# Four-layer transformer with recurrent, sparse, latent and sliding-window mixers and modulation

A Trainium2 kernel in raw Bass, and a series of changes to it. Each change is traced through the code, then its result is given.

The kernel keeps the residual stream in `Hh`, with 512 main columns and 256 further columns that first hold the conditioning vectors (`CB`) and later the context `ctxT`. Python code appends operations to one list per engine (`pe`, `dve`, `act`, `pool`, `sp`); each counted operation adds 1 to its engine's semaphore, and `wait` puts a `wait_ge` in front of the operation that needs a token. Weights arrive as slabs through four `RAW` buffers; those of the linear layers are split into high and low parts and feed matmuls into three `lin` PSUM slots. `mod_step` runs 96 times on dve between the linear layers, filling one `MOD` column pair per call from `CB`; step 95 then queues the DMA that replaces `CB` by `ctxT`. `Norm` sums squares on act and pool as each residual tile is finished, and `apply_norm` writes the scaled, split input of the next layer.

## The inputs

The reference program's inputs, by name, type and shape:

~~~text
x: float32 [1, 512, 1024]
a_norm: float32 [1, 1024]
a_w_in: float32 [1, 1024, 2048]
a_conv_w: float32 [1, 4, 1024]
a_conv_b: float32 [1, 1024]
a_gate_w: float32 [1, 2, 8, 128, 128]
a_gate_b: float32 [1, 2, 1024]
a_lambda: float32 [1, 1024]
a_w_out: float32 [1, 1024, 1024]
kv_norm: float32 [1024]
kv_w: float32 [1024, 1536]
k_norm: float32 [3, 64]
cmp_pos: float32 [2, 32, 64]
cmp_w1: float32 [2, 2048, 256]
cmp_b1: float32 [2, 256]
cmp_w2: float32 [2, 256, 64]
cmp_b2: float32 [2, 64]
b_norm: float32 [1, 1024]
b_w_in: float32 [1, 1024, 1072]
b_gate_b: float32 [1, 48]
q_norm: float32 [1, 64]
b_w_out: float32 [1, 1024, 1024]
f_norm: float32 [2, 1024]
f_w_in: float32 [2, 1024, 5632]
f_w_out: float32 [2, 2816, 1024]
c_2: float32 [1, 1024]
ctx_2: float32 [1, 256, 1024]
c_ctx_2: float32 [1024]
mod_w_2: float32 [2, 1024, 6144]
mod_b_2: float32 [2, 6144]
even_w_in_2: float32 [1, 1024, 1952]
mla_q_norm_2: float32 [1, 256]
mla_kv_norm_2: float32 [1, 128]
mla_w_q_up_2: float32 [1, 256, 768]
mla_w_uk_2: float32 [1, 8, 128, 64]
mla_w_uv_2: float32 [1, 8, 128, 64]
na_rel_bias_2: float32 [1, 8, 15, 31]
even_w_out_2: float32 [1, 1024, 1024]
odd_w_in_2: float32 [1, 1024, 1280]
swa_sinks_2: float32 [1, 16]
odd_w_out_2: float32 [1, 1024, 1024]
ffn_w_gate_up_2: float32 [2, 1024, 5632]
ffn_w_down_2: float32 [2, 2816, 1024]
final_norm_2: float32 [1024]
~~~

## The kernel

This version passes the check below. Parts that the changes do not touch are left out, as marked.

~~~python
import numpy as np
import concourse.bass as bass
from concourse import mybir
from contextlib import ExitStack
F32 = mybir.dt.float32
F32R = mybir.dt.float32r
ALU = mybir.AluOpType
ACT = mybir.ActivationFunctionType
AX = mybir.AxisListType
NEG = -1e30
KB = 1024
def columns(widths):
    at, out = 0, {}
    for name, n in widths:
        out[name] = (at, n)
        at += n
    return out, at
CONST, CONST_N = columns([
    ("ident", 128), ("ones", 128), ("blk", 128), ("r64", 128), ("r32a", 128), ("r64a", 128),
    ("causal", 128), ("band", 128), ("namask", 64), ("cos1", 512), ("sin1", 512),
    ("cosc", 32), ("sinc", 32), ("cmask", 128), ("valid", 1), ("eps", 1),
    ("cosm", 512), ("sinm", 512), ("coss", 512), ("sins", 512)])
VEC, VEC_N = columns([
# ... lines 24 to 28 left out
    def activation(self, *a, **k):
        return lambda e: e.activation(*a, **k)
    def tensor_tensor(self, *a, **k):
        return lambda e: e.tensor_tensor(*a, **k)
    def scalar_tensor_tensor(self, *a, **k):
        return lambda e: e.scalar_tensor_tensor(*a, **k)
    def tensor_scalar(self, *a, **k):
        return lambda e: e.tensor_scalar(*a, **k)
    def tensor_copy(self, *a, **k):
        return lambda e: e.tensor_copy(*a, **k)
    def memset(self, *a, **k):
        return lambda e: e.memset(*a, **k)
    def reciprocal(self, *a, **k):
        return lambda e: e.reciprocal(*a, **k)
    def tensor_reduce(self, *a, **k):
        return lambda e: e.tensor_reduce(*a, **k)
    def tensor_tensor_reduce(self, *a, **k):
        return lambda e: e.tensor_tensor_reduce(*a, **k)
    def tensor_tensor_scan(self, *a, **k):
        return lambda e: e.tensor_tensor_scan(*a, **k)
    def matmul(self, *a, **k):
        return lambda e: e.matmul(*a, **k)
    def transpose(self, *a, **k):
        return lambda e: e.transpose(*a, **k)
    def preload_act_table_set(self, *a, **k):
        return lambda e: e.preload_act_table_set(*a, **k)
LATER = Later()
class Engine:
    def __init__(self, name, sem):
        self.name, self.sem, self.n, self.ops, self.seen = name, sem, 0, [], {}
    def wait(self, *tokens):
        for t in tokens:
            if t is None:
                continue
            if isinstance(t, list):
                self.wait(*t)
                continue
            sem, value = t
            if self.seen.get(id(sem), 0) < value:
                self.seen[id(sem)] = value
                self.ops.append(lambda e, sem=sem, value=value: e.wait_ge(sem, value))
    def do(self, fn, *after, inc=True):
        self.wait(*after)
        op = fn(LATER)
        if not inc:
            self.ops.append(op)
            return None
        self.n += 1
        self.ops.append(lambda e: op(e).then_inc(self.sem, 1))
        return (self.sem, self.n)
    def dma(self, dst, src, sem):
        self.ops.append(lambda e: e.dma_start(dst, src).then_inc(sem, 16))
    def last(self):
        return (self.sem, self.n) if self.n else None
    def emit(self, e):
        for op in self.ops:
            op(e)
class Buffer:
    def __init__(self, ap):
        self.ap, self.free, self.held = ap, [], False
class Ring:
    def __init__(self, aps):
        self.bufs, self.at = [Buffer(a) for a in aps], 0
    def take(self):
        for _ in self.bufs:
            b = self.bufs[self.at % len(self.bufs)]
            self.at += 1
            if not b.held:
                break
        assert not b.held
        b.held = True
        return b
def release(b, *tokens):
    b.free, b.held = list(tokens), False
class Slab:
    pass
def program(nc, W, consts, vecs, xT, ctxT, relb, cond, outT, order):
    found = []
    ctx = ExitStack()
    with ctx:
        base = 16512
        top = [base]
        def at(name, off, shape, dt=F32):
            return nc.alloc_sbuf_tensor_at(name, shape, dt, offset=off)
        def new(name, shape, dt=F32):
# ... lines 114 to 118 left out
            return at(name, off, shape, dt)
        Hh = new("H", [128, 8, 768])
        CON = new("CON", [128, CONST_N])
        VECS = new("VECS", [128, VEC_N])
        NR, NS, AHEAD = 4, 4, 3
        RAW = new("RAW", [128, NR, 1024])
        WH = new("WH", [128, NS, 1024], F32R)
        WL = new("WL", [128, NS, 1024], F32R)
# ... lines 127 to 130 left out
        MOD = new("MOD", [128, 96, 2])
        SM = new("SM", [128, 120])
        KCH, KCL = new("KCH", [128, 4, 32], F32R), new("KCL", [128, 4, 32], F32R)
        IDR, CAUR = new("IDR", [128, 128], F32R), new("CAUR", [128, 128], F32R)
        assert top[0] <= 229344, top[0]
        UH, UL = at("UH", U0, [128, 8, 768], F32R), at("UL", U0 + 24 * KB, [128, 8, 768], F32R)
        UH5, UL5 = at("UH5", U0, [128, 8, 512], F32R), at("UL5", U0 + 16 * KB, [128, 8, 512], F32R)
        HH, HL = at("HH", V0, [128, 8, 768], F32R), at("HL", V0 + 24 * KB, [128, 8, 768], F32R)
        HH5, HL5 = at("HH5", V0, [128, 8, 512], F32R), at("HL5", V0 + 16 * KB, [128, 8, 512], F32R)
        TMP = at("TMP", T0, [128, 4, 768])
        ACC = at("ACC", T0 + 12 * KB, [128, 768])
        RS = at("RS", T0 + 15 * KB, [128, 768])
        PS = ctx.enter_context(nc.psum_tensor("PS", [128, 4096], F32))
        sems = {n: ctx.enter_context(nc.semaphore("s_" + n)) for n in ("pe", "dve", "act", "pool", "in", "vec", "out", "sh")}
        s_x = [ctx.enter_context(nc.semaphore(f"s_x{i}")) for i in range(8)]
        s_raw = [ctx.enter_context(nc.semaphore(f"s_raw{i}")) for i in range(NR)]
        s_rb = [ctx.enter_context(nc.semaphore(f"s_rb{i}")) for i in range(2)]
        pe, dve, act, pool = (Engine(n, sems[n]) for n in ("pe", "dve", "act", "pool"))
        sp = Engine("sp", None)
        lin = Ring([PS[:, 1024 * i:1024 * i + 1024] for i in range(3)])
        aux = Ring([PS[:, 3072 + 512 * i:3584 + 512 * i] for i in range(2)])
        tmps = Ring([TMP[:, i, :] for i in range(4)])
        def con(name, a=0, b=None):
            o, n = CONST[name]
            return CON[:, o + a:o + (n if b is None else b)]
        def vec(name, a=0, b=None):
            o, n = VEC[name]
            return VECS[:, o + a:o + (a + 1 if b is None else b)]
        def everyone():
            return [e.last() for e in (pe, dve, act, pool)]
        def barrier():
            t = everyone()
            for e in (pe, dve, act, pool):
                e.wait(t)
            sp_wait[0] = t
        sp_wait = [[]]
        sp.dma(VECS[:, :], vecs, sems["vec"])
        TV = (sems["vec"], 16)
        for kt in range(8):
            sp.dma(Hh[:, kt, 0:512], xT[:, kt, :], s_x[kt])
        TIN = (sems["in"], 16)
        raws = [Buffer(RAW[:, i, :]) for i in range(NR)]
        splits = [Buffer(None) for _ in range(NS)]
        raw_n, slabs, state = [0] * NR, {}, {"dma": 0, "raw": 0, "split": 0, "use": 0, "nsplit": 0}
        def issue_dma():
            j = state["dma"]
            if order is None or j >= len(order):
                return
            name, idx, width, split = order[j]
            free = [k for k in range(state["raw"], state["raw"] + NR) if not raws[k % NR].held]
            if not free:
                return
            r = free[0] % NR
            state["raw"] = r + 1
            raws[r].held = True
            s = Slab()
            s.raw, s.r, s.width, s.split = raws[r].ap, r, width, split
            sp.wait(raws[r].free)
            raw_n[r] += 16
            src = W[name][idx, :, 0:width]
            dst = RAW[:, r, 0:width]
            sp.dma(dst, src, s_raw[r])
            s.loaded = (s_raw[r], raw_n[r])
            slabs[j] = s
            state["dma"] += 1
        def issue_split(j):
            s = slabs[j]
# ... lines 198 to 200 left out
            state["nsplit"] += 1
            assert not splits[k].held
            splits[k].held = True
            s.k = k
# ... lines 205 to 211 left out
        def slab(name, idx, width=1024, split=True):
            j = state["use"]
            state["use"] += 1
            found.append((name, idx, width, split))
            if order is None:
                s = Slab()
                s.raw, s.hi, s.lo, s.loaded, s.ready = RAW[:, 0, :], WH[:, 0, :], WL[:, 0, :], None, []
                return s
            assert order[j] == (name, idx, width, split)
            while state["split"] < min(j + AHEAD + 1, len(order)):
                if order[state["split"]][3] and splits[state["nsplit"] % NS].held:
                    break
                while state["dma"] <= state["split"]:
                    before = state["dma"]
                    issue_dma()
                    if state["dma"] == before:
                        break
                if state["dma"] <= state["split"]:
                    break
                issue_split(state["split"])
                state["split"] += 1
            assert state["split"] > j
            return slabs[j]
        def done(s, token):
            if order is None:
                return
            if s.split:
                release(splits[s.k], token)
            else:
                release(raws[s.r], token)
                issue_dma()
        if order is not None:
            for _ in range(NR):
                issue_dma()
        sp.dma(CON[:, :], consts, sems["in"])
        sp.dma(Hh[:, :, 512:768], cond, sems["sh"])
        def mm(out, l, r, start, stop, *after, inc=False):
            return pe.do(lambda e: e.matmul(out, l, r, start=start, stop=stop), *after, inc=inc)
        def mm3(out, wh, wl, xh, xl, start, stop, inc=False):
            mm(out, wh, xh, start, False)
            mm(out, wh, xl, False, False)
            return mm(out, wl, xh, False, stop, inc=inc)
        def linear(name, idx, K, X, ready, ranges):
            s = slab(name, idx, K * 128)
            slot = lin.take()
            pe.wait(s.ready, slot.free)
            t = None
            for kt in range(K):
                pe.wait(ready[kt])
                for a, b in ranges:
                    w = slice(kt * 128, kt * 128 + 128)
                    t = mm3(slot.ap[:, a:b], s.hi[:, w], s.lo[:, w], X[0](kt, a, b), X[1](kt, a, b),
                            kt == 0, kt == K - 1, inc=kt == K - 1 and b == ranges[-1][1])
            done(s, t)
            return slot, t
        def linear_many(tiles, K, X, ready, ranges):
            ss = [(slab(name, idx, K * 128), lin.take()) for name, idx in tiles]
            ts = [None] * len(ss)
            for kt in range(K):
                pe.wait(ready[kt])
                w = slice(kt * 128, kt * 128 + 128)
                for i, (s, slot) in enumerate(ss):
                    if kt == 0:
                        pe.wait(s.ready, slot.free)
                    for a, b in ranges:
                        ts[i] = mm3(slot.ap[:, a:b], s.hi[:, w], s.lo[:, w], X[0](kt, a, b), X[1](kt, a, b),
                                    kt == 0, kt == K - 1, inc=kt == K - 1 and b == ranges[-1][1])
            for (s, slot), t in zip(ss, ts):
                done(s, t)
            return {tile: (slot, t) for tile, (_, slot), t in zip(tiles, ss, ts)}
        def by_tile(hi, lo):
            return (lambda kt, a, b: hi[:, kt, a:b]), (lambda kt, a, b: lo[:, kt, a:b])
        T512, T768 = [(0, 512)], [(0, 512), (512, 768)]
        def split_to(src, hi, lo, shift, *after):
            if shift is None:
                th = act.do(lambda e: e.activation(hi, src, ACT.Copy), *after)
                tl = dve.do(lambda e: e.tensor_tensor(lo, src, hi.bitcast(F32), ALU.subtract), th, *after)
            else:
                th = act.do(lambda e: e.activation(hi, src, ACT.Identity, bias=shift), *after)
                tl = dve.do(lambda e: e.scalar_tensor_tensor(lo, src, shift, hi.bitcast(F32), ALU.add, ALU.subtract), th, *after)
            return [th, tl]
        Ht = [[(s_x[kt], 16)] for kt in range(8)]
        class Norm:
            def __init__(self, N, free):
                self.N, self.n, self.t, self.free = N, 0, None, free
            def add(self, kt):
                N = self.N
                if N == 768:
                    act.wait(TCTX)
                if self.n == 0:
                    self.t = act.do(lambda e: e.activation(ACC[:, 0:N], Hh[:, kt, 0:N], ACT.Square), Ht[kt], self.free)
                else:
                    b = tmps.take()
                    t = act.do(lambda e: e.activation(b.ap[:, 0:N], Hh[:, kt, 0:N], ACT.Square), Ht[kt], b.free)
                    if self.n == 7:
                        self.tail = (b, t)
                    else:
                        self.t = pool.do(lambda e: e.tensor_tensor(ACC[:, 0:N], ACC[:, 0:N], b.ap[:, 0:N], ALU.add), t, self.t)
                        release(b, self.t)
                self.n += 1
            def rstd(self):
                N = self.N
                slot = lin.take()
                b, tb = self.tail
                pe.wait(slot.free, self.t)
                for a in range(0, N, 512):
                    mm(slot.ap[:, a:min(a + 512, N)], con("ones"), ACC[:, a:min(a + 512, N)], True, False)
                pe.wait(tb)
                for a in range(0, N, 512):
                    t = mm(slot.ap[:, a:min(a + 512, N)], con("ones"), b.ap[:, a:min(a + 512, N)], False, True, inc=True)
                release(b, t)
                self.read = t
                t = act.do(lambda e: e.activation(RS[:, 0:N], slot.ap[:, 0:N], ACT.Ln, bias=con("eps"), scale=1.0 / 1024), t, rs_free)
                release(slot, t)
                self.t = act.do(lambda e: e.activation(RS[:, 0:N], RS[:, 0:N], ACT.Exp, scale=-0.5), t)
                return self.t
        TCTX = (sems["sh"], 32)
        rs_free = []
        acc_free = []
        def logexp():
            act.do(lambda e: e.preload_act_table_set("natural_log_exp_and_others"), inc=False)
        def apply_norm(t, X, gain, shift, free, parts):
            ready = []
            for kt in range(8):
                toks = []
                b = tmps.take()
                for p, (a, z) in enumerate(parts):
                    td = dve.do(lambda e: e.scalar_tensor_tensor(b.ap[:, a:z], Hh[:, kt, a:z], gain(kt, p), RS[:, a:z],
                                                                 ALU.mult, ALU.mult), Ht[kt], t, b.free)
                    toks += split_to(b.ap[:, a:z], X[0](kt, a, z), X[1](kt, a, z), shift and shift(kt, p), td, free)
                release(b, *toks)
                ready.append(toks)
            rs_free[:] = [dve.last()]
            return ready
        CB = Hh[:, :, 512:768]
        CSt = act.do(lambda e: e.activation(CB, CB, ACT.Silu), (sems["sh"], 16))
        mbt = []
        for j in (8, 32, 56, 80):
            mbt.append(dve.do(lambda e: e.tensor_scalar(vec("mod_b", j, j + 8), vec("mod_b", j, j + 8), 1.0, None, ALU.add), TV))
        mods = [0]
        MODt = []
        def mod_step():
            j = mods[0]
            if j >= 96:
                return
            mods[0] += 1
            s = slab("mod_w", j, 1024, False)
            w = s.raw.rearrange("p (a n) -> p a n", a=4)
            bias = vec("mod_b", j)
            b = tmps.take()
            junk = b.ap[:, 0:512].rearrange("p (a n) -> p a n", a=2)
            half = MOD[:, j, 1:2]
            t = dve.do(lambda e: e.tensor_tensor_reduce(out=junk, in0=w[:, 0:2, :], in1=CB[:, 0:2, :], scale=1.0, scalar=bias,
                                                        op0=ALU.mult, op1=ALU.add, accum_out=half), s.loaded, CSt, mbt, b.free)
            t = dve.do(lambda e: e.tensor_tensor_reduce(out=junk, in0=w[:, 2:4, :], in1=CB[:, 2:4, :], scale=1.0, scalar=half,
                                                        op0=ALU.mult, op1=ALU.add, accum_out=MOD[:, j, 0:1]), t)
            release(b, t)
            t = dve.do(lambda e: e.tensor_tensor_reduce(out=w, in0=w, in1=CB[:, 4:8, :], scale=1.0, scalar=bias,
                                                        op0=ALU.mult, op1=ALU.add, accum_out=half), t)
            done(s, t)
            MODt[:] = [t]
            if j == 95:
                sp.wait(t)
                sp.dma(CB, ctxT, sems["sh"])
        def mod(layer, part, kt, who):
            j = layer * 48 + part * 8 + kt
            return MOD[:, j, who:who + 1]
        def residual(slot, t, m, parts, gate):
            toks = []
            for p, (a, z) in enumerate(parts):
                if gate is None:
                    toks.append(dve.do(lambda e: e.tensor_tensor(Hh[:, m, a:z], slot.ap[:, a:z], Hh[:, m, a:z], ALU.add), t, Ht[m]))
                else:
                    toks.append(dve.do(lambda e: e.scalar_tensor_tensor(Hh[:, m, a:z], slot.ap[:, a:z], gate(m, p), Hh[:, m, a:z],
                                                                        ALU.mult, ALU.add), t, Ht[m]))
            release(slot, *toks)
            Ht[m] = toks
        def ffn(layer_name, X, ready, parts, N, gate, step, norm):
            ranges = T768 if N == 768 else T512
            Hd = (HH, HL) if N == 768 else (HH5, HL5)
            j = 0
            hfree = []
            name = layer_name + "_in"
            first = linear_many([(name, 0), (name, 22), (name, 1)], 8, X, ready, ranges)
            def up(i):
                return first.pop((name, i)) if (name, i) in first else linear(name, i, 8, X, ready, ranges)
            for c, n in enumerate((8, 7, 7)):
                hid = []
                for i in range(n):
                    g, tg = up(j)
                    u, tu = up(22 + j)
                    b1, b2 = tmps.take(), tmps.take()
                    ta = act.do(lambda e: e.activation(b1.ap[:, 0:N], g.ap[:, 0:N], ACT.Silu), tg, b1.free)
                    release(g, ta)
                    tm = dve.do(lambda e: e.tensor_tensor(b2.ap[:, 0:N], b1.ap[:, 0:N], u.ap[:, 0:N], ALU.mult), ta, tu, b2.free)
                    release(u, tm)
                    release(b1, tm)
                    toks = split_to(b2.ap[:, 0:N], Hd[0][:, i, 0:N], Hd[1][:, i, 0:N], None, tm, hfree)
                    release(b2, *toks)
                    hid.append(toks)
                    step()
                    j += 1
                for m in range(8):
                    slot, t = linear(layer_name + "_out", c * 8 + m, n, by_tile(*Hd), hid, ranges)
                    residual(slot, t, m, parts, gate)
                    if c == 2 and norm is not None:
                        norm.add(m)
                    step()
                hfree = [pe.last()]
        parts5 = [(0, 512)]
        act.wait(TV)
        dve.wait(TV)
# ... lines 424 to 431 left out
        acc_free = [N0.read]
        X5 = by_tile(UH5, UL5)
        ready = apply_norm(t, X5, lambda kt, p: vec("a_norm", kt), None, None, parts5)
        Y = at("Y", V0, [128, 8, 512])
        XR = at("XR", V0 + 16 * KB, [128, 8, 512])
        NSP = SM[:, 0:8]
# ... lines 438 to 455 left out
        xrt = []
        first = linear_many([("a_in", 8 + m) for m in range(3)], 8, X5, ready, T512)
        for m in range(8):
            slot, t = first[("a_in", 8 + m)] if m < 3 else linear("a_in", 8 + m, 8, X5, ready, T512)
            b = tmps.take()
            tz = dve.do(lambda e: e.memset(b.ap[:, 0:3], 0.0), b.free)
# ... lines 462 to 470 left out
        for m in range(8):
            slot, t = linear("a_in", m, 8, X5, ready, T512)
            t = act.do(lambda e: e.activation(Y[:, m, :], slot.ap[:, 0:512], ACT.Gelu_apprx_tanh), t)
            release(slot, t)
            tY.append(t)
        ufree = [pe.last()]
        RG = at("RG", U0, [128, 8, 512])
        IG = at("IG", U0 + 16 * KB, [128, 8, 512])
        SG = at("SG", U0 + 32 * KB, [128, 8, 512])
# ... lines 480 to 503 left out
        YH = at("YH", V0 + 16 * KB, [128, 8, 512], F32R)
        YL = at("YL", V0 + 32 * KB, [128, 8, 512], F32R)
# ... lines 506 to 517 left out
        for m in range(8):
            slot, t = linear("a_out", m, 8, by_tile(YH, YL), yrt, T512)
            mod_step()
            residual(slot, t, m, parts5, None)
            norm.add(m)
        logexp()
        t = norm.rstd()
        acc_free = [norm.read]
        barrier()
        ready = apply_norm(t, X5, lambda kt, p: vec("f_norm", kt), None, None, parts5)
        norm = Norm(512, acc_free)
        ffn("f0", X5, ready, parts5, 512, None, mod_step, norm)
        logexp()
        t = norm.rstd()
        rsT = t
        barrier()
        ready = apply_norm(t, X5, lambda kt, p: vec("kv_norm", kt), None, None, parts5)
        KH = [at("KHs", V0, [128, 4, 512], F32R), at("KHw", V0 + 16 * KB, [128, 4, 512], F32R)]
        KL = [at("KLs", V0 + 8 * KB, [128, 4, 512], F32R), at("KLw", V0 + 24 * KB, [128, 4, 512], F32R)]
        VT = at("VT", V0 + 32 * KB, [128, 4, 512])
        OST = at("OST", V0 + 40 * KB, [128, 1024])
        VBD = at("VBD", V0 + 44 * KB, [128, 4, 256])
        KCB = [at("KC0", U0 + 32 * KB, [128, 4, 512]), at("KC1", U0 + 40 * KB, [128, 4, 512])]
        QRAW = at("QRAW", U0 + 32 * KB, [128, 8, 512])
        HID = at("HID", V0 + 40 * KB, [128, 2, 128])
        def pipeline(items):
            active = []
            for g in items:
                active.insert(0, g)
                active = [x for x in active if next(x, "end") != "end"]
            while active:
                active = [x for x in active if next(x, "end") != "end"]
        def rotate(xn, tx, R, cos, sin, out, N, *free):
# ... lines 551 to 559 left out
        ALL, LO, HI = slice(0, 128), slice(0, 64), slice(64, 128)
# ... lines 561 to 573 left out
        def head_norm_rope(slot, t, gain, out, use):
# ... lines 575 to 587 left out
            yield
        first = linear_many([("kv", 4), ("kv", 5), ("kv", 6)], 8, X5, ready, T512)
        def k_tiles():
            for br in range(2):
                for i in range(2):
                    m = 4 + 2 * br + i
                    slot, t = first[("kv", m)] if m < 7 else linear("kv", m, 8, X5, ready, T512)
                    yield head_norm_rope(slot, t, vec("k_norm", 1 + br), None,
                                         lambda x, t, br=br, i=i: key_pair(x, t, 2 * i, lambda r, k: KH[br][r, k, :], lambda r, k: KL[br][r, k, :]))
        pipeline(k_tiles())
        kct = [[], []]
        for kv in range(2):
            KC = KCB[kv]
            for i in range(2):
                slot, t = linear("kv", 2 * kv + i, 8, X5, ready, T512)
                for h in range(2):
                    rows = slice(64 * h, 64 * h + 64)
# ... lines 605 to 628 left out
        vtt = tb
        readyb = apply_norm(rsT, X5, lambda kt, p: vec("b_norm", kt), None, [pe.last()], parts5)
        cmp_t = []
        for kv in range(2):
            KC = KCB[kv]
# ... lines 634 to 657 left out
            if kv == 0:
# ... lines 659 to 662 left out
                N = 124
# ... lines 664 to 707 left out
        QG = SM[:, 56:57]
# ... lines 709 to 713 left out
        def q_tiles():
            for i in range(8):
                slot, t = linear("b_in", i, 8, X5, ready, T512)
                yield head_norm_rope(slot, t, QG, QRAW[:, i, :], lambda x, t: qt.append(t) or [t])
        pipeline(q_tiles())
        slot, t = linear("b_in", 8, 8, X5, ready, T512)
        b = tmps.take()
        t = act.do(lambda e: e.activation(b.ap[:, 0:512], slot.ap[:, 0:512], ACT.Sigmoid, bias=vec("gb")), t, b.free)
        release(slot, t)
        ps = aux.take()
        GA = at("GA", T0 + 12 * KB, [128, 4, 48])
# ... lines 725 to 731 left out
        PB = at("PB", U0 + 32 * KB, [128, 3, 1024])
        PTB = at("PTB", T0, [128, 2, 1024])
        def outputs_of(Q2):
            return tuple((lambda kt, a, b, o=o: Q2[:, :, o + kt, :]) for o in (0, 8))
        stats_n = [0]
        STAT = SM[:, 64:120].rearrange("p (n c) -> p n c", c=8)
        def stat():
            stats_n[0] += 1
            return STAT[:, stats_n[0] % 7, :]
# ... lines 741 to 784 left out
            def maxes(self, ap, m, t):
                a, z = self.spans[0]
                return dve.do(lambda e: e.tensor_reduce(m, ap[:, a:z], AX.X, ALU.max, negate=True), t)
            def scale(self, r, t):
                return t
        def rings(P, PT):
            return (Ring([b.ap for b in lin.bufs[0:2]]), Ring([lin.bufs[2].ap]), Ring(P), Ring(PT), Ring([b.ap for b in aux.bufs]))
# ... lines 792 to 794 left out
        def nsa_units():
            for q in range(4):
                for g in range(4):
# ... lines 798 to 841 left out
                    L = 128 * (q + 1)
# ... lines 843 to 861 left out
                        def maxes(ap, m, t, L=L, n=2 * per):
                            v = ap.rearrange("p (b n) -> p b n", b=n)[:, :, 0:L]
                            return dve.do(lambda e: e.tensor_reduce(m, v, AX.X, ALU.max, negate=True), t)
# ... lines 865 to 878 left out
        def flush(q, nm, src, dst, t):
            toks = []
            for m0 in range(0, nm, 4):
                tp = RNG[1].take()
                for m in range(m0, m0 + 4):
                    tt = pe.do(lambda e: e.transpose(tp.ap[:, 128 * (m - m0):128 * (m - m0) + 128], src[:, 128 * m:128 * m + 128], con("ident")), tp.free, t)
                hi, lo = dst(m0)
                sv = tp.ap[:, 0:512].rearrange("p (m n) -> p m n", m=4)
                if lo is None:
                    last = [act.do(lambda e: e.activation(hi, sv, ACT.Copy), tt)]
                else:
                    last = split_to(sv, hi, lo, None, tt)
                release(tp, *last)
                toks += last
            ost_free[:] = [tt]
            otd[:] = toks
        qx = []
        for i in range(8):
            toks = []
            for j, r in enumerate((LO, HI)):
                toks += query(lambda r: QRAW[r, i, :].rearrange("p (q n) -> p q n", q=4), None, r, lambda r: Q2[r, :, 2 * i + j, :])
            qx.append(toks)
        RNG = rings([PB[:, i, :] for i in range(3)], [PTB[:, 0, :], PTB[:, 1, :]])
        for b in RNG[2].bufs:
            b.free = [qx[7]]
        pe.wait(masks_t)
        pipeline(nsa_units())
        OX = outputs_of(Q2)
        barrier()
        norm = Norm(512, None)
        nothing = [[] for _ in range(8)]
        for m in range(8):
            slot, t = linear("b_out", m, 8, OX, nothing, T512)
            mod_step()
            residual(slot, t, m, parts5, None)
            norm.add(m)
        logexp()
        t = norm.rstd()
        acc_free = [norm.read]
        barrier()
        ready = apply_norm(t, X5, lambda kt, p: vec("f_norm", 8 + kt), None, None, parts5)
        norm = Norm(768, acc_free)
        ffn("f1", X5, ready, parts5, 512, None, mod_step, norm)
        assert mods[0] == 96
        parts = [(0, 512), (512, 768)]
        X = by_tile(UH, UL)
        logexp()
        t = norm.rstd()
        acc_free = [norm.read]
        barrier()
        act.wait(MODt)
        dve.wait(MODt)
        ready = apply_norm(t, X, lambda kt, p: mod(0, 1, kt, p), lambda kt, p: mod(0, 0, kt, p), None, parts)
        QC = at("QC", V0, [128, 2, 768])
        CKV = at("CKV", V0 + 6 * KB, [128, 768])
        KR = at("KR", V0 + 9 * KB, [128, 768])
        NQ = at("NQ", V0 + 12 * KB, [128, 4, 768])
        NK = at("NK", V0 + 24 * KB, [128, 4, 768])
        NV = at("NV", V0 + 36 * KB, [128, 6, 512])
        first = linear_many([("e_in", 4), ("e_in", 5), ("e_in", 6)], 8, X, ready, T768)
        for i in range(8):
            slot, t = first[("e_in", 4 + i)] if i < 3 else linear("e_in", 4 + i, 8, X, ready, T768)
            if i < 4:
                t = act.do(lambda e: e.activation(NQ[:, i, :], slot.ap[:, 0:768], ACT.Copy, scale=0.125), t)
            else:
                t = dve.do(lambda e: e.tensor_copy(NK[:, i - 4, :], slot.ap[:, 0:768]), t)
            release(slot, t)
        ss = [lin.take() for _ in range(3)]
        pe.wait([s.free for s in ss])
        for j in range(4):
            s = slab("e_v", j)
            pe.wait(s.ready)
            for i in range(2):
                kt = 2 * j + i
                w = slice(512 * i, 512 * i + 512)
                for q in range(6):
                    tk = slice(128 * q, 128 * q + 128)
                    o = ss[q // 2].ap[:, 512 * (q % 2):512 * (q % 2) + 512]
                    mm(o, UH[:, kt, tk], s.hi[:, w], kt == 0, False)
                    mm(o, UH[:, kt, tk], s.lo[:, w], False, False)
                    t = mm(o, UL[:, kt, tk], s.hi[:, w], False, kt == 7, inc=i == 1 and q == 5)
            done(s, t)
        for k in range(3):
            tt = act.do(lambda e: e.activation(NV[:, 2 * k:2 * k + 2, :], ss[k].ap.rearrange("p (a n) -> p a n", a=2), ACT.Copy), t)
            release(ss[k], tt)
        MG = SM[:, 0:2]
# ... lines 965 to 1004 left out
        OT = at("OT", U0, [128, 8, 768])
        QN = at("QN", U0 + 24 * KB, [128, 4, 768])
        QR = at("QR", U0 + 36 * KB, [128, 2, 768])
        QRS = at("QRS", U0 + 42 * KB, [128, 2, 768], F32R)
        QLH, QLL = at("QLH", U0 + 12 * KB, [128, 2, 768], F32R), at("QLL", U0 + 18 * KB, [128, 2, 768], F32R)
        KRS, TH = at("KRS", V0 + 3 * KB, [128, 768], F32R), at("TH", T0 + 9 * KB, [128, 768], F32R)
        CKH, CKL = at("CKH", V0 + 6 * KB, [128, 768], F32R), at("CKL", V0 + 9 * KB, [128, 768], F32R)
        CT = at("CT", V0, [128, 6, 128])
# ... lines 1013 to 1048 left out
        RNG = rings([TMP[:, 0, :], TMP[:, 1, :], TMP[:, 3, :]], [TMP[:, 2, :], TP5[:, :]])
# ... lines 1050 to 1124 left out
        NB = at("NB", U0 + 24 * KB, [128, 2, 14, 64])
        N2 = at("N2", V0, [128, 2, 768], F32R)
        NKH = at("NKH", V0 + 6 * KB, [128, 2, 768], F32R)
        NKL = [at("NKL0", U0 + 44 * KB, [128, 768], F32R), at("NKL1", T0 + 12 * KB, [128, 768], F32R)]
        RNG = rings([TMP[:, 0, :], TMP[:, 1, :], TMP[:, 3, :]], [TMP[:, 2, :], RS[:, :]])
# ... lines 1130 to 1140 left out
        NBC = at("NBC", U0 + 32 * KB, [128, 6, 512])
        nb_free = [everyone(), everyone()]
        nbn = [0, 0]
        def na_units():
            nxt = na_head(0)
            for h in range(8):
                i = h % 2
                tq = nxt
                sp.wait(nb_free[i])
                nbn[i] += 16
                sp.dma(NB[:, i, :, :], relb[h], s_rb[i])
                tb = pool.do(lambda e: e.tensor_tensor(NB[:, i, :, :], NB[:, i, :, :], con("namask").unsqueeze(1).to_broadcast([128, 14, 64]), ALU.add),
                             (s_rb[i], nbn[i]))
# ... lines 1154 to 1156 left out
                    keys = T768 if q < 4 else [(512, 768)]
                    u.spans = [(0, 768)] if q < 4 else [(512, 768)]
                    ks = list(range(6)) if q < 4 else [4, 5]
                    u.blocks = [(128 * k, NV[:, k, 64 * h:64 * h + 64], (0, 64), k == ks[0], k == 5) for k in ks]
                    def scores(ap, q=q, i=i, tq=tq, keys=keys):
                        pe.wait(tq)
                        for a, z in keys:
                            mm(ap[:, a:z], N2[:, i, 128 * q:128 * q + 128], NKH[:, i, a:z], True, False)
                            t = mm(ap[:, a:z], N2[:, i, 128 * q:128 * q + 128], NKL[i][:, a:z], False, True, inc=z == 768)
                        nh_free[i] = [t]
                        return t
                    def maxes(ap, m, t, q=q, i=i, tb=tb):
                        s8 = stat()
                        if q >= 4:
                            return dve.do(lambda e: e.tensor_reduce(m, ap[:, 512:768], AX.X, ALU.max, negate=True), t)
                        j = 6 - 2 * q
                        bias = NB[:, i, j:j + 8, :].rearrange("p r c -> p (r c)")
                        t1 = dve.do(lambda e: e.tensor_tensor_reduce(out=ap[:, 0:512], in0=ap[:, 0:512], in1=bias, scale=1.0, scalar=-3e38,
                                                                     op0=ALU.add, op1=ALU.max, accum_out=s8[:, 0:1]), t, tb)
                        nb_free[i] = [t1]
                        t2 = dve.do(lambda e: e.tensor_reduce(s8[:, 1:2], ap[:, 512:768], AX.X, ALU.max), t)
                        return dve.do(lambda e: e.tensor_scalar(m, s8[:, 0:1], s8[:, 1:2], -1.0, ALU.max, ALU.mult), t1, t2)
                    def finish(o, r, t, q=q, h=h):
                        return dve.do(lambda e: e.tensor_scalar(NBC[:, q, 64 * h:64 * h + 64], o[:, 0:64], r[:, 0:1], None, ALU.mult), t)
                    u.scores, u.maxes, u.finish = scores, maxes, finish
                    yield attention(RNG, u)
                    if q == 3 and h < 7:
                        nxt = na_head(h + 1)
        pipeline(na_units())
        t = dve.last()
        for q in range(6):
            flush(q, 4, NBC[:, q, :], lambda m, q=q: (OT[:, 4 + m:8 + m, 128 * q:128 * q + 128], None), [t])
        barrier()
        ready = [split_to(OT[:, kt, :], HH[:, kt, :], HL[:, kt, :], None) for kt in range(8)]
        norm = Norm(768, None)
        gate = lambda part, l: (lambda m, p: mod(l, part, m, p))
        for m in range(8):
            slot, t = linear("e_out", m, 8, by_tile(HH, HL), ready, T768)
            residual(slot, t, m, parts, gate(2, 0))
            norm.add(m)
        logexp()
        t = norm.rstd()
        acc_free = [norm.read]
        barrier()
        ready = apply_norm(t, X, lambda kt, p: mod(0, 4, kt, p), lambda kt, p: mod(0, 3, kt, p), None, parts)
        norm = Norm(768, acc_free)
        ffn("g0", X, ready, parts, 768, gate(5, 0), lambda: None, norm)
        logexp()
        t = norm.rstd()
        acc_free = [norm.read]
        barrier()
        ready = apply_norm(t, X, lambda kt, p: mod(1, 1, kt, p), lambda kt, p: mod(1, 0, kt, p), None, parts)
        SKH, SKL = at("SKH", V0, [128, 2, 768], F32R), at("SKL", V0 + 6 * KB, [128, 2, 768], F32R)
        VS = at("VS", V0 + 12 * KB, [128, 6, 128])
        SKR = at("SKR", V0 + 15 * KB, [128, 768])
        QRAW = at("QRAW2", V0 + 24 * KB, [128, 8, 512])
        OST = at("OST2", V0 + 40 * KB, [128, 1024])
        PB = at("PB2", U0 + 32 * KB, [128, 4, 768])
        def rope_gen(slot, t, scale, out, use):
            b = tmps.take()
            tx = act.do(lambda e: e.activation(b.ap[:, 0:512], slot.ap[:, 0:512], ACT.Copy, scale=scale), t, b.free)
            release(slot, tx)
            yield
            t = rotate(b, tx, "r64a", con("coss"), con("sins"), out, 512)
            use(t)
            release(b, t)
            yield
# ... lines 1224 to 1253 left out
        RNG = rings([PB[:, i, :] for i in range(3)], [PB[:, 3, :], TMP[:, 0, :]])
# ... lines 1255 to 1280 left out
                    def maxes(ap, m, t, h=h, Wd=Wd):
                        t, t2 = t
                        t = act.do(lambda e: e.activation(ap[:, 768:769], vec("sinks", h), ACT.Copy), t)
                        return dve.do(lambda e: e.tensor_reduce(m, ap[:, 512 - Wd:769], AX.X, ALU.max, negate=True), t, t2)
# ... lines 1285 to 1294 left out
        for m in range(8):
            slot, t = linear("o_out", m, 8, OX, nothing, T512)
            residual(slot, t, m, parts5, gate(2, 1))
            norm.add(m)
        logexp()
        t = norm.rstd()
        acc_free = [norm.read]
        barrier()
        ready = apply_norm(t, X5, lambda kt, p: mod(1, 4, kt, p), lambda kt, p: mod(1, 3, kt, p), None, parts5)
        norm = Norm(512, acc_free)
        ffn("g1", X5, ready, parts5, 512, gate(5, 1), lambda: None, norm)
        logexp()
        t = norm.rstd()
        nout = 0
        for kt in range(8):
            b = Hh[:, kt, 0:512]
            td = dve.do(lambda e: e.scalar_tensor_tensor(b, b, vec("final", kt), RS[:, 0:512], ALU.mult, ALU.mult), t, Ht[kt])
            sp.wait(td)
            nout += 16
            sp.dma(outT[:, kt, :], b, sems["out"])
        sp.wait((sems["out"], nout))
        if order is None:
            return found
        assert len(found) == len(order)
        block = ctx.enter_context(nc.Block())
        block.sync(lambda e: sp.emit(e))
        block.gpsimd(lambda e: pool.emit(e))
        block.scalar(lambda e: act.emit(e))
# ... lines 1323 to 1325 left out
def build_consts():
    f = np.float32
    C = np.zeros((128, CONST_N), f)
    def put(name, a):
        o, n = CONST[name]
        C[:, o:o + n] = a
# ... lines 1332 to 1335 left out
    def rot(size):
        h = size // 2
        R = np.zeros((128, 128))
# ... lines 1339 to 1354 left out
    def tables(pos, freq):
        ang = (pos[None, :].astype(f) * freq[:, None].astype(f)).astype(f)
        return np.cos(ang.astype(np.float64)), np.sin(ang.astype(np.float64))
# ... lines 1358 to 1386 left out
def kernel(**inputs):
# ... lines 1388 to 1391 left out
    I = {k: _np.asarray(v) for k, v in inputs.items()}
    f = _np.float32
    def km(w):
        K, M = w.shape
        return w.reshape(K // 128, 128, M // 128, 128).transpose(2, 1, 0, 3).reshape(M // 128, 128, K)
    def kn(w):
        return w.reshape(4, 2, 128, 512).transpose(0, 2, 1, 3).reshape(4, 128, 1024)
# ... lines 1399 to 1406 left out
    W = {}
# ... lines 1408 to 1434 left out
    V = _np.zeros((128, VEC_N), f)
    def put(name, a):
        o, n = VEC[name]
        V[:, o:o + n] = a
    def cols(a):
        return a.reshape(-1, 128).T
    def twice(a):
        return _np.concatenate([a, a], axis=-1).reshape(-1, 128).T
# ... lines 1443 to 1467 left out
    cT = I["ctx_2"][0].T.reshape(8, 128, 256).transpose(1, 0, 2)
    cond = _np.broadcast_to(_np.concatenate([I["c_2"].reshape(8, 128), I["c_ctx_2"].reshape(8, 128)]).reshape(8, 256), (128, 8, 256))
    nc = _bacc.Bacc("TRN2", target_bir_lowering=False, num_devices=1)
    arrays = {}
    def put_in(name, a):
        a = _np.ascontiguousarray(a)
        arrays["in_" + name] = a
        return nc.dram_tensor("in_" + name, a.shape, _mybir.dt.from_np(a.dtype), kind="ExternalInput").ap()
    Wd = {k: put_in(k, a) for k, a in W.items()}
    args = [put_in("consts", build_consts()), put_in("vecs", V), put_in("xT", xT), put_in("ctxT", cT), put_in("relb", relb), put_in("cond", cond)]
    out = nc.dram_tensor("out_0", (128, 8, 512), _mybir.dt.float32, kind="ExternalOutput").ap()
    scratch = _bacc.Bacc("TRN2", target_bir_lowering=False, num_devices=1)
# ... lines 1480 to 1484 left out
~~~

## The check

Each version is built for the chip and then run in the instruction-level simulator with its race detector on. The run must end, and the outputs must be finite and agree with the reference within bounds. A version can fail by a data race (a PSUM bank conflict among them), a semaphore race, a deadlock, NaN or inf, wrong values, a read of memory that it has not written, or a refusal by the build. The simulator fills memory that was never written with NaN and refuses most reads of bytes that still belong to an earlier tile.

## Change 1, to the kernel above

~~~diff
--- before.py
+++ after.py
@@ -918,16 +918,18 @@
         barrier()
         ready = apply_norm(t, X5, lambda kt, p: vec("f_norm", 8 + kt), None, None, parts5)
         norm = Norm(768, acc_free)
-        ffn("f1", X5, ready, parts5, 512, None, mod_step, norm)
-        assert mods[0] == 96
+        for kt in range(8):
+            Ht[kt] = [Ht[kt], (sems["sh"], 16)]
+        ffn("f1", X5, ready, parts5, 512, None, lambda: None, norm)
+        assert mods[0] >= 16
         parts = [(0, 512), (512, 768)]
         X = by_tile(UH, UL)
         logexp()
         t = norm.rstd()
         acc_free = [norm.read]
         barrier()
-        act.wait(MODt)
-        dve.wait(MODt)
+        act.wait(MODt[0])
+        dve.wait(MODt[0])
         ready = apply_norm(t, X, lambda kt, p: mod(0, 1, kt, p), lambda kt, p: mod(0, 0, kt, p), None, parts)
         QC = at("QC", V0, [128, 2, 768])
         CKV = at("CKV", V0 + 6 * KB, [128, 768])
@@ -1187,6 +1189,10 @@
         for q in range(6):
             flush(q, 4, NBC[:, q, :], lambda m, q=q: (OT[:, 4 + m:8 + m, 128 * q:128 * q + 128], None), [t])
         barrier()
+        while mods[0] < 96:
+            mod_step()
+        act.wait(MODt[0])
+        dve.wait(MODt[0])
         ready = [split_to(OT[:, kt, :], HH[:, kt, :], HL[:, kt, :], None) for kt in range(8)]
         norm = Norm(768, None)
         gate = lambda part, l: (lambda m, p: mod(l, part, m, p))
~~~

The change drops mod_step from the f1 ffn, runs the remaining steps after the na_units flush, and adds sems["sh"] at 16 to Ht. Two things are to be checked: whether every MOD column read before the new loop is written and awaited by then, and whether the ctxT DMA queued at j == 95 can complete before Norm.add's wait on TCTX must pass.

Before the new loop the printed reads of `MOD` outside `mod_step` are `mod(0, 1, kt, p)` and `mod(0, 0, kt, p)`, columns 8 to 15 and 0 to 7. The printed steps before f1 are 8 in `a_out`, 46 in f0 and 8 in `b_out`, so columns 0 to 61 are written. `MODt[0]` is step 61's dve token, and both act and dve wait for it. These columns are in place, and the 16 added to `Ht` is met by the cond DMA.

f1 now gets `lambda: None`, so `mods[0]` stays at 62. In its chunk 2, `norm.add(0)` has N 768 and makes `act.wait(TCTX)`, sems["sh"] at 32, while the semaphore holds 16. The ctxT DMA is queued in the new loop, after the `na_units` work. Ahead of it sp has the `sp.wait(raws[r].free)` of later slabs, where it can stop sooner, and `sp.wait(nb_free[i])`; `nb_free` first comes from `everyone()`, whose act token lies beyond that Square. So act waits for sp, and sp waits for act: a deadlock.

A second fault, `apply_norm` reading Silu of cond as context columns, comes later and is never reached.

Verdict: it deadlocks.

Result: the version deadlocked.

~~~text
DeadlockException: Deadlock detected!
simulate(): machine quiescent with 8 timeline(s) still parked — deadlock:
  Core 0: ACT waits for SP, SP waits for ACT.
  Core 0: ACT is stuck at I-3339 (EventSemaphore, just before kernel.py:30): s_sh (Sem107) is 16 and must be >= 32. SP I-1007 (DMACopy, kernel.py:80) would add 16, but comes 92 instructions after I-848, where SP is stuck.
  Core 0: SP is stuck at I-848 (EventSemaphore, just before kernel.py:80): s_act (Sem102) is 734 and must be >= 736. ACT I-3340 (Activation, kernel.py:30) would add 1, but comes 1 instruction after I-3339, where ACT is stuck; 905 more instructions would add to it.
[cut]
~~~

## Change 2, to the kernel above

~~~diff
--- before.py
+++ after.py
@@ -296,8 +296,6 @@
                 self.N, self.n, self.t, self.free = N, 0, None, free
             def add(self, kt):
                 N = self.N
-                if N == 768:
-                    act.wait(TCTX)
                 if self.n == 0:
                     self.t = act.do(lambda e: e.activation(ACC[:, 0:N], Hh[:, kt, 0:N], ACT.Square), Ht[kt], self.free)
                 else:
@@ -325,7 +323,6 @@
                 release(slot, t)
                 self.t = act.do(lambda e: e.activation(RS[:, 0:N], RS[:, 0:N], ACT.Exp, scale=-0.5), t)
                 return self.t
-        TCTX = (sems["sh"], 32)
         rs_free = []
         acc_free = []
         def logexp():
~~~

The change removes TCTX and the act.wait(TCTX) that Norm.add makes when N is 768. Two things are to be checked: whether act's Square over Hh[:, kt, 0:768] in f1 is still ordered after the ctxT DMA into columns 512:768, and whether dve's reads of those columns in the following apply_norm are ordered after sems["sh"] reaches 32.

By the printed calls, 62 steps precede f1, and step 95 is f1's 34th: 16 in chunk 0, 15 in chunk 1, then i == 2 of chunk 2. Eight `f1_in` slabs follow it, then `f1_out` 16, the ninth. `slab` splits at most three slabs beyond the current one, and NR = 4 raw buffers hold at most four unsplit, so seven beyond are queued at most. sp therefore queues `f1_out` 16 after the ctxT DMA.

Both DMAs have 128 partitions outermost and use all 16 engines. Each engine's increment lands only after every earlier write from that engine (the Trainium skill, "DMA: Bandwidth & Descriptors"), so that slab's full count shows that ctxT has landed. The starting kernel passes a race detector, so the matmul reads the slab after its load. The residual waits for that matmul, and Square for kt 0 waits for the residual through `Ht[kt]`. The order holds.

dve's reads in `apply_norm` stand behind that same residual on dve's FIFO queue and also wait for `t` from `rstd`. ctxT's increments precede the slab's on every engine, so sems["sh"] is at 32 there.

Verdict: it passes the check.

Result: the version passed the check.

## Change 3, on top of change 2

~~~diff
--- before.py
+++ after.py
@@ -915,6 +915,8 @@
         barrier()
         ready = apply_norm(t, X5, lambda kt, p: vec("f_norm", 8 + kt), None, None, parts5)
         norm = Norm(768, acc_free)
+        for kt in range(8):
+            Ht[kt] = [Ht[kt], (sems["sh"], 32)]
         ffn("f1", X5, ready, parts5, 512, None, mod_step, norm)
         assert mods[0] == 96
         parts = [(0, 512), (512, 768)]
~~~

The change adds sems["sh"] at 32 to every Ht[kt] just before the f1 ffn, where residual and, through its tokens, Norm.add pick it up. Two things are to be checked: whether Norm.add's Square on all 768 columns is ordered after the ctxT DMA, and whether dve issues mod_step 95, which that DMA waits for, before the first residual that waits for 32.

In f1, `residual` hands `t, Ht[m]` to `dve.do` and then sets `Ht[m] = toks`. `Norm.add` passes `Ht[kt]` to act before the Square over `Hh[:, kt, 0:N]`. The token it waits for therefore comes from a dve instruction placed behind a `wait_ge` on sems["sh"] at 32, so the Square on all 768 columns would follow the ctxT DMA. This place holds.

The printed calls put 62 steps before f1: 8 in `a_out`, 46 in f0, 8 in `b_out`. Step 95 is then f1's 34th call, in chunk 2. The first residual comes in chunk 0, after 8 calls, when only steps 0 to 69 are on dve's list. The wait for 32 is thus appended 26 steps ahead of step 95 on the same in-order queue.

At that wait sems["sh"] is at 16, the cond DMA's share. The next 16 need `sp.dma(CB, ctxT, sems["sh"])`, which sp issues only after `sp.wait(t)` sees step 95's dve token. dve cannot produce that token while it waits for 32. dve waits for sp and sp for dve, and the run deadlocks.

Verdict: it deadlocks.

Result: the version deadlocked.

~~~text
DeadlockException: Deadlock detected!
simulate(): machine quiescent with 42 timeline(s) still parked — deadlock:
  core 0 I-16345: parked on DeviceAcquire { device: Engine { engine: PE, component: WAIT_STAGE }, role: OTHER, parts: DeviceParts { mask: 65535, mode: 0 } }
  core 0 I-16345: parked on SemWait { wait: SyncWait { sync_type: semaphore, id: 101, ant_name: Some("s_dve"), wait_mode: sem_ge_imm, wait_value: Some(1150), wait_reg: None }, receive_overhead_ns: 29 }
  core 0 I-16346: parked on DeviceAcquire { device: Engine { engine: PE, component: WAIT_STAGE }, role: OTHER, parts: DeviceParts { mask: 65535, mode: 0 } }
  core 0 I-16347: parked on DeviceAcquire { device: Engine { engine: PE, component: WAIT_STAGE }, role: OTHER, parts: DeviceParts { mask: 65535, mode: 0 } }
[cut]
~~~
